# A change to a kernel

A Trainium2 kernel in raw Bass. Each change is traced through the code before it is run; then its result is given, and at the end why.

## The inputs

From the reference program:

~~~python
D_MODEL = 1024
BATCH = 1
SEQ = 256
DEPTH = 1
DEC_BATCH = 1
DEC_SEQ = 1024
PAST_LEN = 512
GRID_W = 64
N_HEADS = 8
N_KV_HEADS = 2
HEAD_DIM = 128
ROPE_THETA = 10000.0
ROT_PAIRS_PER_AXIS = HEAD_DIM // 4
Q_BLOCK = 128
GLA_HEADS = 4
GLA_DK = (D_MODEL // 2) // GLA_HEADS
GLA_DV = D_MODEL // GLA_HEADS
GLA_GATE_RANK = 16
GLA_GATE_NORM = 16.0
GLA_CHUNK = 64
N_EXPERTS = 16
EC_CAPACITY_FACTOR = 2
D_FF_EXPERT = D_MODEL
EPS = 1e-6
ATTN_Q = N_HEADS * HEAD_DIM
ATTN_KV = N_KV_HEADS * HEAD_DIM
GLA_K = GLA_HEADS * GLA_DK
GLA_V = GLA_HEADS * GLA_DV
IN_WIDTHS = (ATTN_Q, ATTN_KV, ATTN_KV, GLA_K, GLA_K, GLA_V, GLA_V, GLA_GATE_RANK, GLA_GATE_RANK, 2 * D_MODEL)
D_IN = sum(IN_WIDTHS)
kernel_name = "hybrid_diffusion_gqa_gla_ec_step"
_drawn_inputs = setup_inputs
def setup_inputs(seed: int = 0) -> dict:
    key = jax.random.key(seed)
    ks = jax.random.split(key, 40)
    nrm = lambda i, shape, s: jax.random.normal(ks[i], shape, jnp.float32) * s
    gain = lambda i, shape: 1.0 + nrm(i, shape, 0.05)
    L = DEPTH
    return {
        "x_prompt": nrm(0, (BATCH, SEQ, D_MODEL), 1.0),
        "x_sample": nrm(1, (DEC_BATCH, DEC_SEQ, D_MODEL), 1.0),
        "cache_k": nrm(2, (DEC_BATCH, L, N_KV_HEADS, PAST_LEN, HEAD_DIM), 1.0),
        "cache_v": nrm(3, (DEC_BATCH, L, N_KV_HEADS, PAST_LEN, HEAD_DIM), 1.0),
        "state_gla_fwd": nrm(4, (DEC_BATCH, L, GLA_HEADS, GLA_DK, GLA_DV), 0.5),
        "state_gla_bwd": nrm(5, (DEC_BATCH, L, GLA_HEADS, GLA_DK, GLA_DV), 0.5),
        "c": nrm(6, (DEC_BATCH, D_MODEL), 1.0),
        "c_ctx": nrm(7, (D_MODEL,), 1.0),
        "g_pre_mix": gain(8, (L, D_MODEL)),
        "g_post_mix": gain(9, (L, D_MODEL)),
        "g_pre_ffn": gain(10, (L, D_MODEL)),
        "g_post_ffn": gain(11, (L, D_MODEL)),
        "w_mod": nrm(12, (L, D_MODEL, 6 * D_MODEL), 0.5 * D_MODEL ** -0.5),
        "b_mod": nrm(13, (L, 6 * D_MODEL), 0.02),
        "w_in": nrm(14, (L, D_MODEL, D_IN), D_MODEL ** -0.5),
        "g_q": gain(15, (L, HEAD_DIM)),
        "g_k": gain(16, (L, HEAD_DIM)),
        "w_gk2_f": nrm(17, (L, GLA_GATE_RANK, GLA_K), GLA_GATE_RANK ** -0.5),
        "b_gk_f": nrm(18, (L, GLA_K), 0.1),
        "w_gk2_b": nrm(19, (L, GLA_GATE_RANK, GLA_K), GLA_GATE_RANK ** -0.5),
        "b_gk_b": nrm(20, (L, GLA_K), 0.1),
        "g_gla": gain(21, (L, GLA_DV)),
        "w_pa": nrm(22, (L, ATTN_Q, D_MODEL), ATTN_Q ** -0.5),
        "w_pg": nrm(23, (L, GLA_V, D_MODEL), GLA_V ** -0.5),
        "w_out": nrm(24, (L, D_MODEL, D_MODEL), D_MODEL ** -0.5),
        "w_router": nrm(25, (L, D_MODEL, N_EXPERTS), D_MODEL ** -0.5),
        "w1": nrm(26, (L, N_EXPERTS, D_MODEL, D_FF_EXPERT), D_MODEL ** -0.5),
        "w3": nrm(27, (L, N_EXPERTS, D_MODEL, D_FF_EXPERT), D_MODEL ** -0.5),
        "w2": nrm(28, (L, N_EXPERTS, D_FF_EXPERT, D_MODEL), D_FF_EXPERT ** -0.5),
    }
def setup_inputs(seed=0):
    import zlib
    import numpy as np
    out = dict(_drawn_inputs(seed))
    spreads = {}
    factors = {'state_gla_fwd': 8.0, 'state_gla_bwd': 4.52, 'g_post_ffn': 4.166, 'g_q': 4.767}
    for name, (base, spread) in spreads.items():
        noise = np.random.default_rng([zlib.crc32(name.encode()), seed]).standard_normal(out[name].shape)
        drawn = base * np.exp(spread * noise) if base else spread * noise
        out[name] = __import__('jax').numpy.asarray(drawn.astype(out[name].dtype))
    for name, factor in factors.items():
        out[name] = (out[name] * factor).astype(out[name].dtype)
    return out
~~~

## The kernel

This version passes the check below. Parts that the changes do not touch are left out, as marked.

~~~python
from contextlib import ExitStack
import concourse.bass as bass
from concourse import mybir
F32 = mybir.dt.float32
F32R = mybir.dt.float32r
U32 = mybir.dt.uint32
I32 = mybir.dt.int32
ALU = mybir.AluOpType
ACT = mybir.ActivationFunctionType
AX = mybir.AxisListType.X
ds = bass.ds
P = 128
D = 1024
KD = D // P
N_CTX, N_LAT, N_PAST = 256, 1024, 512
T_CTX, T_LAT = N_CTX // P, N_LAT // P
NT = T_CTX + T_LAT
# ... lines 18 to 20 left out
GH, DK, DV, RANK, CHUNK = 4, 128, 256, 16, 64
# ... lines 22 to 29 left out
BANK = 512
# ... lines 31 to 36 left out
class Chain:
    def __init__(self, eng, sem):
        self.eng, self.sem, self.n, self.off = eng, sem, 0, None
    def at(self, n):
        return n if self.off is None else self.off + n
    def __call__(self, ins):
        self.n += 1
        ins.then_inc(self.sem, 1)
        self.eng.wait_ge(self.sem, self.at(self.n))
# ... lines 46 to 51 left out
def build_program(nc, x_prompt, x_sample, cache_k, cache_v, state_gla_fwd, state_gla_bwd, c, c_ctx,
# ... lines 53 to 57 left out
    with ctx:
        sems = {}
        def S(name):
            if name not in sems:
                sems[name] = ctx.enter_context(nc.semaphore(name))
            return sems[name]
        def sb(name, shape, dt=F32):
            return ctx.enter_context(nc.sbuf_tensor(name, shape, dt))
        ps = ctx.enter_context(nc.psum_tensor("ps", [P, 8 * BANK], F32))
# ... lines 67 to 75 left out
        ident = sb("ident", [P, P])
# ... lines 77 to 87 left out
        ggT = sb("ggT", [P, 2])
# ... lines 89 to 92 left out
        with nc.sbuf_tensor("WK", [P, WORK_N], F32) as WK:
# ... lines 94 to 107 left out
        def work(n, at=None):
            if at is not None:
                used[0] = at
            o = used[0]
            used[0] += n
            assert used[0] <= WORK_N, used[0]
            return WK[:, o:o + n]
# ... lines 115 to 166 left out
        def begin(eng, me, k):
            for e in ("pe", "act", "dve", "pool"):
                if e != me:
                    eng.wait_ge(stage_done[e], k)
        def end(eng, me, stages=1):
            eng.drain().then_inc(stage_done[me], stages)
# ... lines 173 to 262 left out
        def pe_front(pe):
# ... lines 264 to 307 left out
                    pe.wait_ge(S("tile_split"), min(n - 1, NT))
# ... lines 309 to 341 left out
        def act_front(act, ch):
            act.dma_start(ident[:, :], k_ident).then_inc(S("bias_landed"), 16)
# ... lines 344 to 351 left out
            def square_x(t):
# ... lines 353 to 355 left out
                act.activation(sq_t, x_t[t % 3], ACT.Square, accum_out=ss1[:, t:t + 1]).then_inc(S("x_sumsq"), 1)
# ... lines 357 to 390 left out
            for n, (u, t) in enumerate(qkv_steps):
# ... lines 392 to 400 left out
                act.activation(sqk[:, 0:w], bank(b, w), ACT.Square).then_inc(S("qk_squared"), 1)
# ... lines 402 to 411 left out
                        act.activation(kT[0][:, g, 0:N_PAST], bank(6 + g), ACT.Copy).then_inc(S("tile_high"), 1)
# ... lines 413 to 441 left out
        def dve_front(dve, ch):
# ... lines 443 to 474 left out
                                  kT[0][:, :, cols].bitcast(F32), ALU.subtract).then_inc(S("tile_split"), 1)
# ... lines 476 to 482 left out
            for n, (u, t) in enumerate(qkv_steps):
# ... lines 484 to 489 left out
                if n == max(late) + 3:
                    ch(dve.tensor_tensor(G1[:, :, :], modT[:, 16:24, :], g(1), ALU.mult))
                    ch(dve.scalar_tensor_tensor(A2[:, :, :], modT[:, 32:40, :], 1.0, g(2), ALU.add, ALU.mult))
# ... lines 493 to 497 left out
                ch(dve.tensor_reduce(ssq[:, 0:H], sqk[:, 0:w].rearrange("p (h d) -> p h d", h=H), AX, ALU.add))
# ... lines 499 to 503 left out
                dve.tensor_scalar(varq[:, 0:H], ssq[:, 0:H], 1.0 / HD, EPS, ALU.mult, ALU.add).then_inc(S("qk_var"), 1)
# ... lines 505 to 512 left out
                if t >= T_CTX:
# ... lines 514 to 524 left out
                    m = dve.tensor_tensor(r[:, :, :, 1], t1, t2, ALU.add)
# ... lines 526 to 533 left out
                        dve.wait_ge(S("tile_high"), g_ + 1)
                        m = dve.tensor_tensor(kT[1][:, g_, 0:N_PAST], bank(6 + g_), kT[0][:, g_, 0:N_PAST].bitcast(F32), ALU.subtract)
                    m.then_inc(S("tile_split"), 1)
            end(dve, "dve", 3)
        Pb = [work(1536, at=0)] + [work(1536)]
# ... lines 539 to 548 left out
        def over_tiles(eng, tile):
            for T in range(T_CTX + 1):
                tile(T)
            with eng.Fori(T_CTX + 1, LAST) as T:
# ... lines 553 to 558 left out
        def pool_attn(pool, ch):
            begin(pool, "pool", 3)
# ... lines 561 to 565 left out
                    pool.wait_ge(S("tile_high"), T * HKV + (HKV + g + 1))
# ... lines 567 to 570 left out
        def pe_attn(pe):
            begin(pe, "pe", 3)
            def scores(T, k):
                nk, k0, _ = tile_plan(T)
# ... lines 575 to 586 left out
            def turn(T, k):
# ... lines 588 to 590 left out
                for b in range(nk):
                    m = pe.transpose(ps[:, sset(k) + at[b]:sset(k) + at[b] + P], Pb[k % 2][:, b * P:(b + 1) * P], ident[:, :])
# ... lines 593 to 595 left out
            def weigh(T, q, part, plan):
                nk, _, v0 = plan
# ... lines 598 to 623 left out
        def dve_attn(dve, ch):
            begin(dve, "dve", 3)
# ... lines 626 to 665 left out
        def act_attn(act, ch):
            begin(act, "act", 3)
            def exps(T, k):
# ... lines 669 to 671 left out
                act.activation(Pb[b][:, 0:w], ps[:, sset(k):sset(k) + w], ACT.Exp, bias=nmx[:, b:b + 1],
                               scale=SCALE, accum_out=sma[:, b:b + 1]).then_inc(S("probs_ready"), 1)
# ... lines 674 to 690 left out
                    .then_inc(S("tile_high"), 1)
# ... lines 692 to 721 left out
        def merge(u0, branch, tag, k_stage, add):
# ... lines 723 to 727 left out
                return hT[:, :, t * P:(t + 1) * P] if v % 2 == 0 else branch(t)
            def gate_tile(t, cb):
# ... lines 730 to 737 stand in the diff
                    if m >= 4:
                        pv, pt = steps_m[m - 4]
                        pe.wait_ge(S("gates_made" if pv % 2 == 0 else "tiles_merged"), n0 + (pv // 2) * NT + pt + 1)
                    for k in range(KD):
                        if t == 0:
                            pe.wait_ge(S("weights_split"), w0 + v * KD + k + 1)
                        for n, (a, b) in enumerate(((high, high), (high, low), (low, high))):
                            i = pe.matmul(bank(m % 4), Tsplit[a][:, m % 2, k, :], Wsplit[b][:, k, :], start=(k == 0 and n == 0), stop=(k == KD - 1 and n == 2))
                        if t == NT - 1 and k < KD - 1:
                            i.then_inc(S("weights_chunk_used"), 1)
# ... lines 748 to 753 stand in the diff
                    if k < KD - 1:
# ... lines 755 to 762 stand in the diff
                    act.activation(Tsplit[0][:, m % 2, :, :], stationary(m), ACT.Copy).then_inc(S("tile_high"), 1)
                def weights_high(v):
                    u = u0 + v
                    act.wait_ge(w_full[slot[u]], w_ready[u])
                    for k in range(KD):
                        chunk_free(act, v, k)
# ... lines 769 to 775 stand in the diff
                        weights_high(v + 1)
                    if v % 2 == 0:
                        act.wait_ge(S("merge_tile_done"), m0 + m + 1)
                        if add and v:
                            act.wait_ge(S("tiles_merged"), n0 + NT)
                        dst = bank(4 + t - KD) if add and t >= KD else gate_tile(t, v // 2)
                        act.activation(dst, bank(m % 4), ACT.Sigmoid).then_inc(S("gates_made"), 1)
                    elif add and t in (3, 4):
                        act.wait_ge(S("tiles_merged"), n0 + (v // 2) * NT + (t - 2))
# ... lines 785 to 792 stand in the diff
                    dve.wait_ge(S("tile_high"), high0 + m + 1)
                    dve.tensor_tensor(Tsplit[1][:, m % 2, :, :], stationary(m), Tsplit[0][:, m % 2, :, :].bitcast(F32), ALU.subtract).then_inc(S("tile_split"), 1)
                def weights_low(v):
                    u = u0 + v
                    dve.wait_ge(w_full[slot[u]], w_ready[u])
                    for k in range(KD):
                        chunk_free(dve, v, k)
                        dve.wait_ge(S("weights_high"), w0 + v * KD + k + 1)
                        dve.tensor_tensor(Wsplit[1][:, k, :], Wslot[slot[u]][:, k, :], Wsplit[0][:, k, :].bitcast(F32), ALU.subtract).then_inc(S("weights_split"), 1)
# ... lines 802 to 807 stand in the diff
                        weights_low(v + 1)
                    if v % 2 == 1:
                        cb = v // 2
                        dve.wait_ge(S("gates_made"), n0 + cb * NT + t + 1)
                        dve.wait_ge(S("merge_tile_done"), m0 + m + 1)
                        if add and t >= KD:
                            dve.wait_ge(S("gates_moved"), 2 * cb + t - KD + 1)
                        dst, gate = mix[:, t, cb * BLK:(cb + 1) * BLK], gate_tile(t, cb)
                        if add:
                            ch(dve.tensor_tensor(gate, gate, bank(m % 4), ALU.mult))
                            i = dve.tensor_tensor(dst, dst, gate, ALU.add)
                        else:
                            i = dve.tensor_tensor(dst, gate, bank(m % 4), ALU.mult)
                        i.then_inc(S("tiles_merged"), 1)
                end(dve, "dve")
            return pe_merge, act_merge, dve_merge
        def pool_idle(k):
            def f(pool, ch):
                begin(pool, "pool", k)
# ... lines 827 to 829 left out
        pe_ma, act_ma, dve_ma = merge(ma_u, lambda t: attn_out[:, t, :, :], 0, 4, False)
        def sp_ma(sp):
            begin(sp, "sp", 4)
# ... lines 833 to 837 left out
        wg = R2[0:33, 3 * 2 * N_TOK + N_TOK:3 * 2 * N_TOK + N_TOK + 2 * GH * DK].rearrange("p (r n) -> p r n", r=2)
        NCH = 3
        CH = ((T_CTX * P, 512), (T_CTX * P + 512, 512), (0, 256))
# ... lines 841 to 847 stand in the diff
        kdT = [spare[:, s, :].rearrange("p (d n) -> p d n", d=2) for s in range(2)]
        am = spare[:, 2:4, :]
        amc = [spare[:, 4 + s, :].rearrange("p (s n) -> p s n", s=2) for s in range(2)]
        on = [spare[:, 6 + s, :] for s in range(2)]
        dec = st[:, 0:4 * NT].rearrange("p (d c) -> p d c", d=2)
        gst = st[:, 52:64]
# ... lines 854 to 856 left out
        NI = len(pairs)
# ... lines 858 to 860 left out
        def slot_of(i, d_):
            return int(pairs[i][d_] > pairs[i][1 - d_])
# ... lines 863 to 865 left out
        FRESH = [i for i in range(NI) if all(t not in pairs[q] for q in range(i) for t in pairs[i])]
        NF = len(FRESH)
        done_in = {t: max(i for i in range(NI) if t in pairs[i]) for t in range(NT)}
        v_order, r_order = [], []
        for i in range(NI):
            v_order += [t for t in pairs[i] if t not in v_order]
            r_order += [t for t in pairs[i] if done_in[t] == i]
        v_step = {0: (2, 3), 1: (4, 5), 2: (6, 7), 3: (8,), 4: (9,)}
        r_step = {5: (0, 1), 6: (2, 3), 7: (4, 5), 8: (6, 7), 9: (8,), 10: (9,)}
        finished = {i: [n for n, t in enumerate(r_order) if done_in[t] == i] for i in range(NI)}
        TAIL = finished[NI - 1]
        def raw_out(h):
            return R2[:, h * 2 * N_TOK:(h + 1) * 2 * N_TOK].rearrange("p (a t n) -> p t a n", a=2, t=NT)
        def sp_gla(sp):
            begin(sp, "sp", 5)
# ... lines 881 to 885 left out
            for h in range(GH):
                if h:
                    sp.wait_ge(S("tile_out"), h * NI)
                    sp.wait_ge(S("ctx_state_stored"), 32 * h)
                for d_, src in ((0, state_gla_fwd), (1, state_gla_bwd)):
                    sp.dma_start(Sst[d_][0], src[0, 0, h]).then_inc(S("state_landed"), 16)
                if h + 1 < GH:
                    for u in (gla_u + 2 * h + 2, gla_u + 2 * h + 3):
                        load_unit(sp, u)
                else:
                    load_unit(sp, mb_u)
# ... lines 897 to 904 stand in the diff
                m.then_inc(S("low_rank_done"), 1)
            pe.wait_ge(S("low_rank_kept"), 3)
            pe.wait_ge(S("gate_weights_landed"), 64)
            def gate(h, n):
# ... lines 909 to 911 left out
                elif h:
                    pe.wait_ge(S("state_moved"), h * 2 * NI)
                for d_ in range(2):
                    m = pe.matmul(ps[:, (4 + d_) * BANK:(4 + d_) * BANK + w], wg[0:33, d_, h * DK:(h + 1) * DK], gkT[0:33, c0:c0 + w], start=True, stop=True)
                m.then_inc(S("gate_logits"), 1)
            def query_key(h, n, a):
# ... lines 918 to 920 left out
                if n == 0 and h:
                    pe.wait_ge(S("intra_masked") if a == 0 else S("kd_kept"), h * NF if a == 0 else h * NI)
                if n == 1 and h:
                    pe.wait_ge(S("r_used"), h * NT - 1 + a)
# ... lines 925 to 930 left out
            def values(h, m_):
# ... lines 932 to 936 left out
                gemm(pe, bank(2 + m_ % 2, DV), lambda q: hT[:, q, t * P:(t + 1) * P], gla_u % 2, DV, 2 * DK).then_inc(S("v_done"), 1)
            def gates_r(h, n):
                t = r_order[n]
# ... lines 940 to 943 left out
                else:
                    pe.wait_ge(S("r_used"), h * NT + n - 1)
                gemm(pe, bank(2 + n % 2, DV), lambda q: hT[:, q, t * P:(t + 1) * P], (gla_u + 1) % 2, DV).then_inc(S("r_done"), 1)
            def turn_keys(h, i):
                pe.wait_ge(S("k_gated"), h * NCH + (3 if i == 0 else max(part_of(t) for t in pairs[i]) + 1))
                if i:
                    pe.wait_ge(S("kd_kept"), h * NI + i)
                for d_ in range(2):
                    t = pairs[i][d_]
                    m = pe.transpose(ps[:, BANK + d_ * P:BANK + (d_ + 1) * P], kDec[d_][:, t * P:(t + 1) * P], ident[:, :])
                m.then_inc(S("kd_turned"), 1)
            def intra(h, i):
# ... lines 956 to 958 left out
                else:
                    pe.wait_ge(S("intra_masked"), h * NF + f)
                for s_, t in enumerate(pairs[i]):
                    for d_ in range(2):
                        o = (2 * s_ + d_) * P
                        m = pe.matmul(ps[:, o:o + P], KE[d_][:, t * P:(t + 1) * P], QE[d_][:, t * P:(t + 1) * P], start=True, stop=True)
                m.then_inc(S("intra_done"), 1)
            def out(h, i):
                if i == 0:
                    pe.wait_ge(S("state_landed"), h * 32 + 32)
                if i in FRESH:
                    pe.wait_ge(S("intra_summed"), h * NF + FRESH.index(i) + 1)
                if h or i:
                    pe.wait_ge(S("out_kept"), h * NI + i)
                pe.wait_ge(S("state_moved"), h * 2 * NI + 2 * i + 1)
                for d_ in range(2):
                    t = pairs[i][d_]
                    o = 6 * BANK + slot_of(i, d_) * DV
                    if i in FRESH:
                        pe.matmul(ps[:, o:o + DV], amc[FRESH.index(i) % 2][:, d_, :], vg[:, t, :], start=True, stop=False, skip_group_check=True)
                    for x in range(2):
                        c_ = chunks_of[d_][x]
                        rows = slice(c_ * CHUNK, (c_ + 1) * CHUNK)
                        m = pe.matmul(ps[rows, o:o + DV], QE[d_][:, t * P + c_ * CHUNK:t * P + (c_ + 1) * CHUNK], Sst[d_][(2 * i + x) % 3],
                                      start=(i not in FRESH), stop=(x == 1 or i not in FRESH), skip_group_check=True)
                m.then_inc(S("tile_out"), 1)
            def chunk_kv(h, i):
                pe.wait_ge(S("kd_kept"), h * NI + i + 1)
# ... lines 987 to 989 left out
                else:
                    pe.wait_ge(S("state_moved"), h * 2 * NI + 2 * i)
                for x in range(2):
                    for d_ in range(2):
                        t, c_ = pairs[i][d_], chunks_of[d_][x]
                        rows = slice(c_ * CHUNK, (c_ + 1) * CHUNK)
                        o = (4 + c_) * BANK + d_ * DV
# ... lines 997 to 1011 stand in the diff
                if j in r_step and part < len(r_step[j]):
                    gates_r(h, r_step[j][part])
            for h in range(GH):
# ... lines 1015 to 1020 left out
                if h:
                    turn_out(h - 1, TAIL[0])
                query_key(h, 1, 1)
                if h:
                    turn_out(h - 1, TAIL[1])
# ... lines 1026 to 1029 left out
                for j in range(NI + 1):
                    if j < NI:
# ... lines 1032 to 1036 left out
                    if turned:
                        turn_out(h, turned[0])
                    if j >= 1:
                        out(h, j - 1)
                    fill(h, j, 1)
                    if turned:
# ... lines 1043 to 1050 stand in the diff
            for n, (c0, w) in enumerate(((0, 512), (512, 512), (1024, 256))):
                act.wait_ge(S("low_rank_done"), n + 1)
# ... lines 1053 to 1076 left out
            def keep_keys(h, i):
                act.wait_ge(S("kd_turned"), h * NI + i + 1)
                if i >= 2:
                    act.wait_ge(S("chunk_kv"), 2 * (h * NI + i - 1))
                act.activation(kdT[i % 2], ps[:, BANK:BANK + 2 * P].rearrange("p (d n) -> p d n", d=2), ACT.Copy).then_inc(S("kd_kept"), 1)
            def keep_values(h, m_):
                act.wait_ge(S("v_done"), h * NT + m_ + 1)
                act.activation(vg[:, v_order[m_], :], bank(2 + m_ % 2, DV), ACT.Copy).then_inc(S("v_kept"), 1)
                if m_ == NT - 1:
                    act.sem_inc(w_free[gla_u % 2], 1)
            def swish_gate(h, n):
                g = h * NT + n
                act.wait_ge(S("r_done"), g + 1)
                if g >= 4:
                    act.wait_ge(S("gated_out"), g - 3)
                ch(act.activation(rs[n % 4], bank(2 + n % 2, DV), ACT.Exp, scale=-1.0))
                ch(act.activation(rs[n % 4], rs[n % 4], ACT.Ln, bias=1.0))
                act.activation(rs[n % 4], rs[n % 4], ACT.Exp, scale=-1.0).then_inc(S("r_gated"), 1)
# ... lines 1095 to 1106 stand in the diff
                if j in r_step and part < len(r_step[j]):
                    swish_gate(h, r_step[j][part])
            for h in range(GH):
                softplus(h, 0)
                if h:
                    for n in TAIL:
                        square(h - 1, n)
# ... lines 1114 to 1120 left out
                for j in range(NI + 1):
                    if j < NI:
                        keep_keys(h, j)
                    fill(h, j, 0)
# ... lines 1125 to 1132 stand in the diff
            ch(pool.memset(gkT[32:33, :], 1.0))
            pool.memset(wg[:, :, :], 0.0).then_inc(S("gla_cleared"), 1)
            ch(pool.memset(carry[:, :], 1.0))
            pool.memset(carry[:, 0::CHUNK], 0.0).then_inc(S("gla_cleared"), 1)
            for g in range(GH * NT):
                c = g % 2
                pool.wait_ge(S("out_squared"), g + 1)
                if g >= 2:
                    pool.wait_ge(S("gated_out"), g - 1)
                ch(pool.tensor_scalar(gst[:, 2 + c:3 + c], gst[:, c:c + 1], 1.0 / DV, EPS, ALU.mult, ALU.add))
                pool.tensor_tensor(gst[:, 4 + c:5 + c], gst[:, 2 + c:3 + c], mhalf[:, 0:1], ALU.pow).then_inc(S("out_rstd"), 1)
            pool.wait_ge(S("ctx_state_stored"), 32 * GH)
            end(pool, "pool")
        def dve_gla(dve, ch):
            begin(dve, "dve", 5)
            ch(dve.memset(am, 0.0))
            dve.wait_ge(S("gla_cleared"), 2)
            def sums(h, n):
# ... lines 1151 to 1157 left out
                ch(dve.tensor_tensor_scan(gA[:, 0, cols], carry[:, 0:w], gB[:, 0, cols], 0.0, ALU.mult, ALU.add))
                ch(dve.tensor_tensor_scan(gA[:, 1, cols], carry[:, 0:w], gB[:, 1, cols], 0.0, ALU.mult, ALU.add))
# ... lines 1160 to 1163 left out
                dve.tensor_tensor(gB[:, 1, cols], gC[:, 1, cols], gB[:, 1, cols], ALU.add).then_inc(S("sums_ready"), 1)
# ... lines 1165 to 1177 left out
            def masked(h, i):
                f = FRESH.index(i)
                dve.wait_ge(S("intra_done"), h * NF + f + 1)
                dve.copy_predicated(am, keep[:, :].unsqueeze(1).broadcast_to([P, 2, 2 * P]), bank(0).rearrange("p (s n) -> p s n", s=2)).then_inc(S("intra_masked"), 1)
                dve.wait_ge(S("intra_masked"), h * NF + f + 1)
                dve.tensor_tensor(amc[f % 2], am[:, :, 0:P], am[:, :, P:2 * P], ALU.add).then_inc(S("intra_summed"), 1)
                dve.wait_ge(S("intra_summed"), h * NF + f + 1)
            def states(h, i):
                if i == 0:
                    dve.wait_ge(S("state_landed"), h * 32 + 32)
                else:
                    dve.wait_ge(S("tile_out"), h * NI + i)
                dve.wait_ge(S("chunk_kv"), 2 * (h * NI + i + 1))
                for x in range(2):
                    if i + x >= 1:
                        dve.wait_ge(S("state_moved"), h * 2 * NI + 2 * i + x)
                    for d_ in range(2):
                        s_, c_ = 2 * i + x, chunks_of[d_][x]
                        at = 2 * pairs[i][d_] + c_
                        if i == T_LAT - 1 and x == 1:
                            m = dve.memset(Sst[d_][(s_ + 1) % 3], 0.0)
                        else:
                            m = dve.scalar_tensor_tensor(Sst[d_][(s_ + 1) % 3], Sst[d_][s_ % 3], dec[:, d_, at:at + 1],
                                                         ps[:, (4 + c_) * BANK + d_ * DV:(4 + c_) * BANK + (d_ + 1) * DV], ALU.mult, ALU.add)
                        if d_ == 0:
                            ch(m)
                    m.then_inc(S("state_moved"), 1)
            def keep_out(h, i):
                dve.wait_ge(S("tile_out"), h * NI + i + 1)
                dst = raw_out(h)[:, tiles_of(i), :, :]
                src = bank(6).rearrange("p (s a n) -> p s a n", s=2, a=2)
                if i not in FRESH:
                    dve.wait_ge(S("out_kept"), h * NI + i)
                    m = dve.tensor_tensor(dst, dst, src, ALU.add)
                else:
                    m = dve.tensor_copy(dst, src)
                m.then_inc(S("out_kept"), 1)
            def swish(h, n):
                g = h * NT + n
# ... lines 1217 to 1236 stand in the diff
                    for n in TAIL:
                        finish(h - 1, n)
# ... lines 1239 to 1241 left out
                if h:
                    keep_finished(h - 1, TAIL[0])
                gated(h, 1)
                if h:
                    keep_finished(h - 1, TAIL[1])
                gated(h, 2)
                for j in range(NI + 1):
# ... lines 1249 to 1253 left out
                    if turned:
                        keep_finished(h, turned[0])
# ... lines 1256 to 1259 left out
                    if turned:
                        keep_finished(h, turned[1])
                    if j in r_step and len(r_step[j]) > 1:
# ... lines 1263 to 1274 stand in the diff
                    sp.wait_ge(S("tiles_merged"), 4 * NT)
                load_unit(sp, u)
# ... lines 1277 to 1281 left out
        G1b = [work(D, at=0)] + [work(D)]
        xr = [work(D) for _ in range(2)]
        x1b = [work(D) for _ in range(2)]
        xh = [work(D) for _ in range(2)]
        sqo = work(D)
        h2T = [work(D).rearrange("p (k t) -> p k t", k=KD) for _ in range(2)]
# ... lines 1288 to 1291 left out
        def pe_bcast(pe, n, b):
# ... lines 1293 to 1295 left out
            for k in range(4):
                m = pe.matmul(ps[:, b * BANK + k * P:b * BANK + (k + 1) * P], colb[:, k, :], ident[:, :], start=True, stop=True)
# ... lines 1298 to 1300 left out
        def sp_out(sp):
            begin(sp, "sp", 7)
# ... lines 1303 to 1317 left out
        def pe_out(pe):
            begin(pe, "pe", 7)
            def mix_turn(t):
# ... lines 1321 to 1325 left out
                for k in range(KD):
                    m = pe.transpose(ps[:, 4 * BANK + k * P:4 * BANK + (k + 1) * P], mix[:, t, k * P:(k + 1) * P], ident[:, :])
# ... lines 1328 to 1343 left out
            def turn(t):
# ... lines 1345 to 1350 left out
                for k in range(KD):
                    m = pe.transpose(ps[:, 4 * BANK + k * P:4 * BANK + (k + 1) * P], xh[t % 2][:, k * P:(k + 1) * P], ident[:, :])
# ... lines 1353 to 1363 left out
            def turn_aff(t):
# ... lines 1365 to 1367 left out
                pe.transpose(ps[0:NE, 7 * BANK:7 * BANK + P], aff[:, t % 2, :], ident[:, :]).then_inc(S("aff_turned"), 1)
# ... lines 1369 to 1388 left out
        def act_out(act, ch):
            begin(act, "act", 7)
# ... lines 1391 to 1398 left out
            def square_mix(t):
                act.wait_ge(S("out_done"), 2 * t + 2)
                for cb in range(2):
                    ch(act.activation(sqo[:, cb * BLK:(cb + 1) * BLK], bank(2 * (t % 2) + cb), ACT.Square, accum_out=so[:, cb:cb + 1]))
                act.sem_inc(S("mix_squared"), 1)
            def square_x1(t):
                act.wait_ge(S("x1_made"), t + 1)
                act.activation(sqo[:, :], x1b[t % 2], ACT.Square, accum_out=so[:, 2:3]).then_inc(S("x1_squared"), 1)
# ... lines 1407 to 1416 left out
            def soft(t):
                act.wait_ge(S("router_max"), t + 1)
                act.activation(aff[:, t % 2, :], bank(6, NE), ACT.Exp, bias=so[:, 8:9], accum_out=so[:, 9:10]).then_inc(S("router_exp"), 1)
# ... lines 1420 to 1444 left out
        def pool_out(pool, ch):
            begin(pool, "pool", 7)
# ... lines 1447 to 1452 left out
        def dve_out(dve, ch):
            begin(dve, "dve", 7)
# ... lines 1455 to 1471 left out
            def residual(t):
                j = kind_of(t)
                dve.wait_ge(S("mix_squared"), t + 1)
                ch(dve.tensor_tensor(so[:, 3:4], so[:, 0:1], so[:, 1:2], ALU.add))
                ch(dve.tensor_scalar(so[:, 4:5], so[:, 3:4], 1.0 / D, EPS, ALU.mult, ALU.add))
# ... lines 1477 to 1485 left out
                dve.tensor_tensor(x1b[t % 2], x1b[t % 2], xr[t % 2], ALU.add).then_inc(S("x1_made"), 1)
                dve.wait_ge(S("x1_made"), t + 1)
            def normal(t):
                dve.wait_ge(S("x1_squared"), t + 1)
                ch(dve.tensor_scalar(so[:, 5:6], so[:, 2:3], 1.0 / D, EPS, ALU.mult, ALU.add))
# ... lines 1491 to 1496 left out
            def keep_h2(t):
# ... lines 1498 to 1501 left out
                for k in range(4, 8):
                    ch(dve.tensor_scalar(h2T[t % 2][:, k, :], ps[:, 4 * BANK + k * P:4 * BANK + (k + 1) * P],
                                         A2[:, k, j:j + 1], modT[:, 24 + k, j:j + 1], ALU.mult, ALU.add))
# ... lines 1505 to 1551 left out
        def best_eight(dve, ch, kind, r):
            _, lo, hi, at, cap = kinds[kind]
# ... lines 1554 to 1559 left out
        def dve_topk(dve, ch):
# ... lines 1561 to 1575 left out
        def pe_topk(pe):
# ... lines 1577 to 1599 left out
        def act_topk(act, ch):
# ... lines 1601 to 1715 left out
        def pe_moe(pe):
# ... lines 1717 to 1739 left out
            def turn_ctx(e):
                pe.wait_ge(S("ctx_kept"), e + 1)
                for m_ in range(4):
                    o = 5 * BANK + m_ * P
                    m = pe.transpose(ps[:, o:o + P], ctx_up[:, m_ * P:(m_ + 1) * P], ident[:, :])
# ... lines 1745 to 1748 left out
                    pe.wait_ge(S("tile_split"), X_LOW + x_split(e))
# ... lines 1750 to 1754 left out
                        pe.wait_ge(S("tile_split"), X_LOW + hid_split(e, q // 2))
# ... lines 1756 to 1797 left out
        def act_moe(act, ch):
            begin(act, "act", 9)
# ... lines 1800 to 1815 left out
                act.activation(x_parts[0], xf, ACT.Copy).then_inc(S("tile_high"), 1)
# ... lines 1817 to 1819 left out
                act.activation(hid_parts[0][:, 4 * h:4 * h + 4, :], src, ACT.Copy).then_inc(S("tile_high"), 1)
# ... lines 1821 to 1884 left out
        def dve_moe(dve, ch):
            begin(dve, "dve", 9)
            def keep_slots(e):
                dve.wait_ge(S("slots_turned"), 2 * slots_before(e) + 2)
                for k in range(4, 8):
                    o = 6 * BANK + k * P
                    ch(dve.tensor_scalar(xf[:, k, :], ps[:, o:o + P], A2[:, k, 1:2], modT[:, 24 + k, 1:2], ALU.mult, ALU.add))
                dve.sem_inc(S("slots_kept_dve"), 1)
            def keep_ctx_slots(g):
                dve.wait_ge(S("slots_turned"), 2 * ctx_slots_before(g) + 2)
                for k in range(4, 8):
                    src = ps[:, 6 * BANK + k * P:6 * BANK + (k + 1) * P].rearrange("p (e c) -> p e c", e=GE)
                    ch(dve.tensor_scalar(xc[:, :, k, :], src, A2[:, k, 0:1], modT[:, 24 + k, 0:1], ALU.mult, ALU.add))
                dve.sem_inc(S("slots_kept_dve"), 1)
            def x_low(e):
                dve.wait_ge(S("tile_high"), X_HIGH + x_split(e))
                dve.tensor_tensor(x_parts[1], xf, x_parts[0].bitcast(F32), ALU.subtract).then_inc(S("tile_split"), 1)
            def hid_low(e, h):
                dve.wait_ge(S("tile_high"), X_HIGH + hid_split(e, h))
                src = bank(6 + h).rearrange("p (k c) -> p k c", k=4)
                ks = slice(4 * h, 4 * h + 4)
                dve.tensor_tensor(hid_parts[1][:, ks, :], src, hid_parts[0][:, ks, :].bitcast(F32), ALU.subtract).then_inc(S("tile_split"), 1)
# ... lines 1907 to 1947 left out
        sqf = work(D, at=64)
        landed_before = [0] * 3 + [NT // 2] * 2
        sf_, vf, rf = st[:, 0:10], st[:, 10:20], st[:, 20:30]
        def sp_final(sp):
            begin(sp, "sp", 10)
# ... lines 1953 to 1958 left out
            sp.wait_ge(S("ctx_state_stored"), 32 * GH)
            sp.wait_ge(S("new_k_stored"), 16 * 2 * HKV * T_CTX)
        def pe_final(pe):
            begin(pe, "pe", 10)
            end(pe, "pe")
        def act_final(act, ch):
            begin(act, "act", 10)
            for t in range(NT):
                act.wait_ge(S(f"rows_landed{t // 2}"), 16 * (landed_before[t // 2] + 1))
                act.activation(sqf, ff[:, t, :], ACT.Square, accum_out=sf_[:, t:t + 1]).then_inc(S("x_sumsq"), 1)
                act.wait_ge(S("x_sumsq"), NT + t + 1)
            end(act, "act")
        def pool_final(pool, ch):
            begin(pool, "pool", 10)
            for t in range(NT):
                pool.wait_ge(S("x_sumsq"), NT + t + 1)
                ch(pool.tensor_scalar(vf[:, t:t + 1], sf_[:, t:t + 1], 1.0 / D, EPS, ALU.mult, ALU.add))
                pool.tensor_tensor(rf[:, t:t + 1], vf[:, t:t + 1], mhalf[:, 0:1], ALU.pow).then_inc(S("x_rstd"), 1)
            end(pool, "pool")
        def dve_final(dve, ch):
            begin(dve, "dve", 10)
            dve.wait_ge(S("x1_back"), 16)
            for t in range(NT):
                j = kind_of(t)
                dve.wait_ge(S("x_rstd"), NT + t + 1)
                ch(dve.scalar_tensor_tensor(ff[:, t, :], ff[:, t, :], rf[:, t:t + 1], G2b[j], ALU.mult, ALU.mult))
# ... lines 1985 to 1993 stand in the diff
        def _(sp):
# ... lines 1995 to 1997 left out
        def _(pe):
            for f in STAGES_PE:
                f(pe)
        @block.scalar
        def _(act):
            ch = Chain(act, S("act_chain"))
            for f in STAGES_ACT:
                f(act, ch)
        @block.vector
        def _(dve):
            ch = Chain(dve, S("dve_chain"))
            for f in STAGES_DVE:
                f(dve, ch)
        @block.gpsimd
        def _(pool):
# ... lines 2013 to 2018 left out
_OUTS = [(1, N_CTX, D), (1, N_LAT, D), (1, 1, HKV, N_CTX, HD), (1, 1, HKV, N_CTX, HD), (1, 1, GH, DK, DV), (1, 1, GH, DK, DV)]
# ... lines 2020 to 2023 left out
    upto, after = i[:, None] <= i[None, :], i[:, None] > i[None, :]
    since, before = i[:, None] >= i[None, :], i[:, None] < i[None, :]
# ... lines 2026 to 2051 left out
~~~

## The check

Each version is built for the chip and then run in the instruction-level simulator with its race detector on. The run must end, and the outputs must be finite and agree with the reference within bounds. A version can fail by a data race, a semaphore race, a deadlock, NaN or inf, wrong values, a read of memory that it has not written, or a refusal by the build. The simulator fills memory that was never written with NaN and refuses most reads of bytes that still belong to an earlier tile.

## Change 1, to the kernel above

~~~diff
--- before.py
+++ after.py
@@ -730,8 +730,9 @@
                 if not add:
                     return mix[:, t, cb * BLK:(cb + 1) * BLK]
                 return Wslot[sig_slot][:, t % KD, :]
-            def pe_merge(pe):
-                begin(pe, "pe", k_stage)
+            def pe_merge(pe, behind=()):
+                if not add:
+                    begin(pe, "pe", k_stage)
                 high, low = 0, 1
                 for m, (v, t) in enumerate(steps_m):
                     pe.wait_ge(S("tile_split"), low0 + m + 1)
@@ -748,6 +749,8 @@
                     i.then_inc(S("merge_tile_done"), 1)
                     if t == 0:
                         pe.sem_inc(w_free[slot[u0 + v]], 1)
+                    if 1 <= m <= len(behind):
+                        behind[m - 1](pe)
                 end(pe, "pe")
             def chunk_free(eng, v, k):
                 if v >= 1:
@@ -755,8 +758,9 @@
                         eng.wait_ge(S("weights_chunk_used"), c0 + (v - 1) * (KD - 1) + k + 1)
                     else:
                         eng.wait_ge(S("merge_tile_done"), m0 + v * NT)
-            def act_merge(act, ch):
-                begin(act, "act", k_stage)
+            def act_merge(act, ch, behind=None):
+                if not add:
+                    begin(act, "act", k_stage)
                 def tile_high(m):
                     if m >= 2:
                         act.wait_ge(S("merge_tile_done"), m0 + m - 1)
@@ -769,7 +773,13 @@
                         act.activation(Wsplit[0][:, k, :], Wslot[slot[u]][:, k, :], ACT.Copy).then_inc(S("weights_high"), 1)
                 tile_high(0)
                 weights_high(0)
+                if behind:
+                    behind(act)
                 for m, (v, t) in enumerate(steps_m):
+                    if add and (v, t) == (0, KD - 2):
+                        act.wait_ge(S("gated_out_turned"), GH * NT)
+                    if add and (v, t) == (0, NT - 1):
+                        act.wait_ge(S("gated_out_kept"), GH * NT)
                     if m + 1 < len(steps_m):
                         tile_high(m + 1)
                     if t == NT - 1 and v < 3:
@@ -785,8 +795,9 @@
                         act.wait_ge(S("gates_made"), n0 + (v // 2 + 1) * NT)
                         act.activation(gate_tile(KD + t - 3, v // 2), bank(4 + t - 3), ACT.Copy).then_inc(S("gates_moved"), 1)
                 end(act, "act")
-            def dve_merge(dve, ch):
-                begin(dve, "dve", k_stage)
+            def dve_merge(dve, ch, behind=()):
+                if not add:
+                    begin(dve, "dve", k_stage)
                 def tile_low(m):
                     if m >= 2:
                         dve.wait_ge(S("merge_tile_done"), m0 + m - 1)
@@ -802,6 +813,10 @@
                 tile_low(0)
                 weights_low(0)
                 for m, (v, t) in enumerate(steps_m):
+                    if m < len(behind):
+                        behind[m](dve, ch)
+                    if add and (v, t) == (0, NT - 1):
+                        dve.wait_ge(S("gated_out_kept"), GH * NT)
                     if m + 1 < len(steps_m):
                         tile_low(m + 1)
                     if t == NT - 1 and v < 3:
@@ -841,7 +856,8 @@
         gA, gB, gC = (work(2 * N_TOK, at=n * 2 * N_TOK).rearrange("p (d t) -> p d t", d=2) for n in range(3))
         QE, KE, kDec = (gA[:, 0, :], gB[:, 1, :]), (gB[:, 0, :], gC[:, 1, :]), (gC[:, 0, :], gA[:, 1, :])
         vg = work(NT * DV, at=6 * N_TOK).rearrange("p (t n) -> p t n", t=NT)
-        Sst = [[work(DV) for _ in range(3)] for _ in range(2)]
+        sst_blocks = [work(DV) for _ in range(6)]
+        Sst = [[sst_blocks[2 * n + d_] for n in range(3)] for d_ in range(2)]
         rs = [work(DV), work(DV), gqk[:, :, :].rearrange("p a n -> p (a n)"), w_lr[:, :, :].rearrange("p a n -> p (a n)")]
         ogT = R2[:, :].rearrange("p (k t) -> p k t", k=KD)
         spare = Wslot[(gla_u + 1) % 2][:, :, DV:2 * DV]
@@ -897,8 +913,41 @@
                 sp.wait_ge(S("state_moved"), (h + 1) * 2 * NI)
                 for d_, dst in ((0, new_sf), (1, new_sb)):
                     sp.dma_start(dst[0, 0, h], Sst[d_][(2 * NI) % 3]).then_inc(S("ctx_state_stored"), 16)
+        def turn_finished(pe, h, n):
+            g = h * NT + n
+            pe.wait_ge(S("gated_out"), g + 1)
+            if g:
+                pe.wait_ge(S("gated_out_kept"), g)
+            for a in range(2):
+                o = 7 * BANK + a * P
+                m = pe.transpose(ps[:, o:o + P], on[n % 2][:, a * P:(a + 1) * P], ident[:, :])
+            m.then_inc(S("gated_out_turned"), 1)
+        def square_out(act, h, n):
+            t, g = r_order[n], h * NT + n
+            act.wait_ge(S("out_kept"), h * NI + done_in[t] + 1)
+            if g >= 2:
+                act.wait_ge(S("gated_out_turned"), g - 1)
+            act.activation(on[n % 2].rearrange("p (a n) -> p a n", a=2), raw_out(h)[:, t, :, :], ACT.Square,
+                           accum_out=gst[:, n % 2:n % 2 + 1]).then_inc(S("out_squared"), 1)
+        def finish_out(dve, h, n):
+            t, g, c = r_order[n], h * NT + n, n % 2
+            dve.wait_ge(S("out_rstd"), g + 1)
+            dve.wait_ge(S("r_used"), g + 1)
+            dve.scalar_tensor_tensor(on[c].rearrange("p (a n) -> p a n", a=2), raw_out(h)[:, t, :, :], gst[:, 4 + c:5 + c],
+                                     rs[n % 4].rearrange("p (a n) -> p a n", a=2), ALU.mult, ALU.mult).then_inc(S("gated_out"), 1)
+        def keep_turned_out(dve, ch, h, n):
+            t, g = r_order[n], h * NT + n
+            dve.wait_ge(S("gated_out_turned"), g + 1)
+            for a in range(2):
+                o = 7 * BANK + a * P
+                m = dve.tensor_scalar(ogT[:, 2 * h + a, t * P:(t + 1) * P], ps[:, o:o + P], ggT[:, a:a + 1], None, ALU.mult)
+                if a == 0:
+                    ch(m)
+            m.then_inc(S("gated_out_kept"), 1)
         def pe_gla(pe):
             begin(pe, "pe", 5)
+            def turn_out(h, n):
+                turn_finished(pe, h, n)
             for n, (c0, w) in enumerate(((0, 512), (512, 512), (1024, 256))):
                 for k in range(KD):
                     m = pe.matmul(ps[0:32, n * BANK:n * BANK + w], w_lr[:, k, :], hT[:, k, c0:c0 + w], start=(k == 0), stop=(k == KD - 1))
@@ -997,15 +1046,6 @@
                         m = pe.matmul(ps[:, o:o + DV], kdT[i % 2][rows, d_, :], vg[rows, t, :], start=True, stop=True)
                         if x == 1:
                             m.then_inc(S("chunk_kv"), 1)
-            def turn_out(h, n):
-                g = h * NT + n
-                pe.wait_ge(S("gated_out"), g + 1)
-                if g:
-                    pe.wait_ge(S("gated_out_kept"), g)
-                for a in range(2):
-                    o = 7 * BANK + a * P
-                    m = pe.transpose(ps[:, o:o + P], on[n % 2][:, a * P:(a + 1) * P], ident[:, :])
-                m.then_inc(S("gated_out_turned"), 1)
             def fill(h, j, part):
                 if j in v_step and part < len(v_step[j]):
                     values(h, v_step[j][part])
@@ -1043,8 +1083,6 @@
                         turn_out(h, turned[1])
                     if j < NI:
                         chunk_kv(h, j)
-            for n in TAIL:
-                turn_out(GH - 1, n)
             end(pe, "pe")
         def act_gla(act, ch):
             begin(act, "act", 5)
@@ -1095,12 +1133,7 @@
                 if n == NT - 1:
                     act.sem_inc(w_free[(gla_u + 1) % 2], 1)
             def square(h, n):
-                t, g = r_order[n], h * NT + n
-                act.wait_ge(S("out_kept"), h * NI + done_in[t] + 1)
-                if g >= 2:
-                    act.wait_ge(S("gated_out_turned"), g - 1)
-                act.activation(on[n % 2].rearrange("p (a n) -> p a n", a=2), raw_out(h)[:, t, :, :], ACT.Square,
-                               accum_out=gst[:, n % 2:n % 2 + 1]).then_inc(S("out_squared"), 1)
+                square_out(act, h, n)
             def fill(h, j, part):
                 if j in v_step and part < len(v_step[j]):
                     keep_values(h, v_step[j][part])
@@ -1125,8 +1158,6 @@
                     fill(h, j, 1)
                     for n in finished.get(j - 2, ()):
                         square(h, n)
-            for n in TAIL:
-                square(GH - 1, n)
             end(act, "act")
         def pool_gla(pool, ch):
             begin(pool, "pool", 5)
@@ -1217,20 +1248,9 @@
                 dve.wait_ge(S("r_gated"), g + 1)
                 dve.tensor_tensor(rs[n % 4], rs[n % 4], bank(2 + n % 2, DV), ALU.mult).then_inc(S("r_used"), 1)
             def finish(h, n):
-                t, g, c = r_order[n], h * NT + n, n % 2
-                dve.wait_ge(S("out_rstd"), g + 1)
-                dve.wait_ge(S("r_used"), g + 1)
-                dve.scalar_tensor_tensor(on[c].rearrange("p (a n) -> p a n", a=2), raw_out(h)[:, t, :, :], gst[:, 4 + c:5 + c],
-                                         rs[n % 4].rearrange("p (a n) -> p a n", a=2), ALU.mult, ALU.mult).then_inc(S("gated_out"), 1)
+                finish_out(dve, h, n)
             def keep_finished(h, n):
-                t, g = r_order[n], h * NT + n
-                dve.wait_ge(S("gated_out_turned"), g + 1)
-                for a in range(2):
-                    o = 7 * BANK + a * P
-                    m = dve.tensor_scalar(ogT[:, 2 * h + a, t * P:(t + 1) * P], ps[:, o:o + P], ggT[:, a:a + 1], None, ALU.mult)
-                    if a == 0:
-                        ch(m)
-                m.then_inc(S("gated_out_kept"), 1)
+                keep_turned_out(dve, ch, h, n)
             for h in range(GH):
                 sums(h, 0)
                 if h:
@@ -1263,12 +1283,31 @@
                         swish(h, r_step[j][1])
                     for n in finished.get(j - 2, ()):
                         finish(h, n)
-            for n in TAIL:
-                finish(GH - 1, n)
-            for n in TAIL:
-                keep_finished(GH - 1, n)
             end(dve, "dve")
         pe_mb, act_mb, dve_mb = merge(mb_u, lambda t: ogT[:, :, t * P:(t + 1) * P], 1, 6, True)
+        def pe_gla_mb(pe):
+            pe.wait_ge(S("intra_masked"), GH * NF)
+            pe.wait_ge(S("kd_kept"), GH * NI)
+            pe.wait_ge(S("r_used"), GH * NT)
+            def turn_last(n):
+                return lambda eng: turn_finished(eng, GH - 1, n)
+            pe_mb(pe, [turn_last(n) for n in TAIL])
+        def act_gla_mb(act, ch):
+            act.wait_ge(S("tile_out"), GH * NI)
+            act.wait_ge(S("state_moved"), GH * 2 * NI)
+            def squares(eng):
+                for n in TAIL:
+                    square_out(eng, GH - 1, n)
+            act_mb(act, ch, squares)
+        def dve_gla_mb(dve, ch):
+            def first(eng, chain):
+                for n in TAIL:
+                    finish_out(eng, GH - 1, n)
+                eng.wait_ge(S("gated_out"), GH * NT)
+                eng.wait_ge(S("ctx_state_stored"), 32 * GH)
+            def keep_last(n):
+                return lambda eng, chain: keep_turned_out(eng, chain, GH - 1, n)
+            dve_mb(dve, ch, [first] + [keep_last(n) for n in TAIL])
         def sp_mb(sp):
             for u in (mb_u + 1, mb_u + 2, mb_u + 3, out_u, out_u + 1):
                 if slot[u] == sig_slot:
@@ -1985,9 +2024,9 @@
                 dve.tensor_tensor(ff[:, t, :], ff[:, t, :], x1r[:, t, :], ALU.add).then_inc(S(f"y_made{t % 2}"), 1)
             end(dve, "dve")
         STAGES_SP = [sp_front, sp_attn, sp_ma, sp_gla, sp_mb, sp_out, sp_topk, sp_moe, sp_final]
-        STAGES_PE = [pe_front, pe_attn, pe_ma, pe_gla, pe_mb, pe_out, pe_topk, pe_moe, pe_final]
-        STAGES_ACT = [act_front, act_attn, act_ma, act_gla, act_mb, act_out, act_topk, act_moe, act_final]
-        STAGES_DVE = [dve_front, dve_attn, dve_ma, dve_gla, dve_mb, dve_out, dve_topk, dve_moe, dve_final]
+        STAGES_PE = [pe_front, pe_attn, pe_ma, pe_gla, pe_gla_mb, pe_out, pe_topk, pe_moe, pe_final]
+        STAGES_ACT = [act_front, act_attn, act_ma, act_gla, act_gla_mb, act_out, act_topk, act_moe, act_final]
+        STAGES_DVE = [dve_front, dve_attn, dve_ma, dve_gla, dve_gla_mb, dve_out, dve_topk, dve_moe, dve_final]
         STAGES_POOL = [pool_front, pool_attn, pool_idle(4), pool_gla, pool_idle(6), pool_out,
                        pool_idle(8), pool_moe, pool_final]
         @block.sync
~~~

### Trace

**Step 1. Hunks, in order.**
- `pe_merge`: `begin` only when not `add`; after tile m in 1..len(behind), runs `behind[m - 1](pe)`.
- `act_merge`: `begin` conditional; `behind(act)` after `weights_high(0)`; waits on `gated_out_turned` at (0, 6) and `gated_out_kept` at (0, 9).
- `dve_merge`: `begin` conditional; `behind[m](dve, ch)` heads trip m; a `gated_out_kept` wait at (0, 9).
- `Sst`: the same six 256-column blocks, now `Sst[d][n]` = block 2n+d.
- Four shared helpers replace the local bodies: `turn_finished`, `square_out`, `finish_out`, `keep_turned_out` (bank 7, `on`, `gst`, `rs`, R2).
- The four TAIL loops leave the gla stages on PE, ACT and DVE.
- New wrappers `pe_gla_mb`, `act_gla_mb`, `dve_gla_mb`, and the stage lists.

**Step 2. Constants.** The definition of `pairs` is left out. `r_step` and the `i == T_LAT - 1` memset fit eight latent pairs plus two context pairs, giving NI = 10, FRESH of five pairs and TAIL = [8, 9]. For h = 3 the tail is g = 38 and 39. `(2 * NI) % 3` = 2, so the stored final states are `Sst[d][2]`, which are blocks 4 and 5.

**Step 3. Does PE overwrite a PSUM bank still being read?** The Trainium skill's PSUM page says two engines in one bank and quadrant at once raise an error, so each bank needs its own wait. Merge tiles use `bank(m % 4)`.
- Bank 0 was last read by `copy_predicated`: `intra_masked` >= GH*NF.
- Bank 1 was last read by `keep_keys`: `kd_kept` >= 40.
- Banks 2 and 3 were last read by `swish` on DVE, which follows ACT's `r_gated`: `r_used` >= 40. `keep_values` reads come earlier on ACT's FIFO than the last `swish_gate` reads.

Banks 4 and 5 receive ACT's gates at t = 8 and 9. Their last users are `chunk_kv` and `states`, and ACT waits `state_moved` >= 80. Bank 6 is not touched by this merge. Bank 7 holds only the tail transposes. All eight are covered.

**Step 4. Do the merge's splits overwrite live WK columns?** The placement of `Wsplit` and `Tsplit` is left out. The gla layout in view is gA, gB, gC at 0..7680, `vg` to 10240, six `Sst` blocks to 11776, `rs[0:2]` to 12288. The splits total 2·4096 + 2·2048 = 12288 columns if packed from 0, which would put `Tsplit[1]` exactly on `Sst` and `rs`. This packing is the hardest case suggested by the code.

ACT's `tile_high(0)` and `weights_high(0)` would land on gA, gB and `vg`. PE reads those in `intra`, `out` and `chunk_kv`; `act.wait_ge(S("tile_out"), GH * NI)` covers `out`, and `state_moved` >= 80 follows `chunk_kv`. Transposes of `kDec` and `intra` precede `out` in PE order, and MATMULs complete in order.

DVE's `tile_low(0)` follows `tile_high(0)`, so it inherits those waits. `Tsplit[1][:, 0]` is 1024 columns, blocks 0 to 3: `Sst[d][0]` and `Sst[d][1]`. PE has read them and DVE's last state read is counted in `state_moved` 80. Under the old block order, the d = 0 final state was block 2, so the reordering is what keeps the outgoing DMA sources, blocks 4 and 5, clear here.

`tile_low(1)` would cover blocks 4, 5 and `rs[0]`, `rs[1]`. TAIL needs `rs[8 % 4]` = `rs[0]` and `rs[9 % 4]` = `rs[1]`. Trip 0 runs `first` before `tile_low(1)`: both `finish_out` calls, then `gated_out` >= 40 and `ctx_state_stored` >= 128. That closes reads by DVE and the DMA.

**Step 5. The gate tiles and `on`.** `gate_tile(t, 0)` is `Wslot[sig_slot][:, t % 8, :]`. `sig_slot` is set in a left-out line. If it is (gla_u + 1) % 2, rows 0..1 hold `kdT`, 2..3 `am`, 4..5 `amc`, and 6..7 `on`. ACT writes gate 0 after `merge_tile_done` m0+1, so PE's reads of `kdT`, `amc` and the gate weights are complete. `am`'s last read signals `intra_summed`, which PE's `out` awaited at the last FRESH pair. Row 6 is written at m = 6, behind `gated_out_turned` >= 40, meaning PE has transposed both tail tiles. Row 7 follows.

**Step 6. Can the tail deadlock?** First trips:
- ACT: `tile_high(0)`, `weights_high(0)`; `mb_u` is loaded by `sp_gla` at h = 3. Then the square for g = 38 needs `gated_out_turned` >= 37 and g = 39 needs 38; the in-loop turns reach 38 (n = 7).
- Pool at g = 39 needs `out_squared` 40 and `gated_out` 38, both available without a later merge step.
- DVE: `tile_low(0)`, `weights_low(0)`, `first` (needs `out_rstd` 39, 40), then `tile_low(1)` after ACT's `tile_high(1)`.
- PE m = 0 needs split 1; m = 1 needs split 2, then turns g = 38 (`gated_out_kept` 38).
- DVE m = 1 keeps g = 38 on turned 39, then issues `tile_low(2)`; PE m = 2 uses it, then turns g = 39 on kept 39. DVE m = 2 keeps g = 39.

A middle trip, m = 6: ACT's wait for turned 40 depends on PE m = 2 alone. Last affected trip, m = 9: kept 40 was issued in DVE trip 2. No cycle appears. SP waits only on `state_moved` before storing, so `ctx_state_stored` 128 is reachable.

**Step 7. Does the second merge unit read unfinished `ogT`?** `steps_m` is left out; the (0, 9) tests assume v-major order. `tile_high(m + 1)` at m = 9 begins v = 1 and reads `ogT`; both ACT and DVE wait `gated_out_kept` >= 40 just before. `ogT` for h = 3 overlays `raw_out(3)` at the same columns. Each overwrite follows `gated_out_turned` for that tile, hence `gated_out`, hence the last raw read.

**Step 8. `gst` and `on` reuse across stages.** The square for g = 38 rewrites `gst[:, 0]`, whose previous Pool read belongs to g = 36; turned >= 37 implies it was gated and read. Pool's result column is guarded by `gated_out` >= g - 1. These guards moved with the bodies unchanged.

**Step 9. Semaphores without the barrier.** `tile_high` and `weights_high` come from ACT, `tile_split` and `weights_split` from DVE, `merge_tile_done` from PE. `w_free` of the `mb_u` slot has ACT then PE increments; ACT's is required before the load, and that load precedes PE's, so they are ordered. `stage_done` still gets one increment per stage: gla's `end` makes 6, merge's makes 7; `pool_idle(6)` meets 6 and `begin(…, 7)` stays exact.

**Step 10. Legality and names.** Operands are those of the old bodies. `behind[m](dve, ch)` matches lambdas of two arguments, `behind(act)` one. `pe_ma` and its peers use the empty defaults. The wrappers are called after `pe_mb` and the helpers exist.

**Step 11. Weighing.** No fault is found in the printed lines. The riskiest new access is `tile_low(1)` over the outgoing state blocks and `rs`, closed by `eng.wait_ge(S("ctx_state_stored"), 32 * GH)` after the `finish_out` calls. The remaining doubt is the unseen placement of the splits and of `sig_slot`. The forecast is a pass.

Verdict before the run: it passes the check (chance of passing: 84 in 100).

### Result

The version passed the check. It also gave the right result on a Trainium2 chip.

## Why change 1 passed

A near version failed with a data race:

~~~text
RaceCondition: Single-core race (core 0)
WRITE(tile_low) without proper synchronization with prior op READ(WK) which is DVE instruction #1427, but this WRITE is only synchronized with DVE instructions through #1417.
[cut]
~~~

From that version to this one:

~~~diff
--- before.py
+++ after.py
@@ -1304,4 +1304,5 @@
                 for n in TAIL:
                     finish_out(eng, GH - 1, n)
+                eng.wait_ge(S("gated_out"), GH * NT)
                 eng.wait_ge(S("ctx_state_stored"), 32 * GH)
             def keep_last(n):
~~~

The tightest place is DVE's trip 0. `first` runs both `finish_out` calls, and their `scalar_tensor_tensor` reads `rs[8 % 4]` and `rs[9 % 4]`, both in WK. The same trip then issues `tile_low(1)`. If the splits are packed from column 0 (their placement is not printed), `Tsplit[1][:, 1]` covers columns 11264 to 12288: state blocks 4 and 5, `rs[0]` and `rs[1]`.

The near version differs by one line, `eng.wait_ge(S("gated_out"), GH * NT)`. Without it, DVE waits on nothing that counts the `finish_out` instructions: `ctx_state_stored` follows the state stores, and `tile_high` follows ACT. The message says so: `WRITE(tile_low)` against `READ(WK)`, DVE #1427, with the write synchronized only through #1417. #1427 is likely a `finish_out` read of `rs`. Each `finish_out` increments `gated_out`, so reaching 40 counts both as complete.

The deciding rule comes from the message: program order on DVE alone does not order a read with a later overwrite. The Trainium skill's VectorE page says DRAIN does not make a same-engine read-after-write safe; it does not settle this write-after-read case.

Before the change, `keep_finished` waited on `gated_out_turned`, and `end` drained DVE before the merge. The near version on a chip: not run.

The trace in hindsight. The forecast was right. Step 4 decided it: it set `tile_low(1)` against `rs[0]`, `rs[1]` and the outgoing states, and named both waits.

Step 11 is false where it says the access over the "state blocks and `rs`" is "closed by" the `ctx_state_stored` wait. That wait covers only the stores' reads; `rs` needs `gated_out` >= 40, and the near version had the former wait and raced. Step 6 overstates that SP "waits only on `state_moved` before storing": in the same trip of its loop SP first waits on `tile_out` and on the earlier stores' `ctx_state_stored` and issues `load_unit(sp, mb_u)`. Step 8 is loose in saying that "these guards moved": Pool's `gated_out` wait stayed in `pool_gla`. Neither slip touches the forecast.

Step 2 inferred `pairs`, step 4 assumed the split packing, step 5 guessed `sig_slot`, step 7 assumed `steps_m`, and step 9 rested on the unseen `load_unit`. The pass settles that the real placement raised no fault in the check, without confirming each guess.

To carry over. When a stage barrier is removed so that the next stage reuses work memory, check every same-engine read of the old data against the first overwrite. Find a wait that proves that very read complete, or an explicit drain; a wait on another reader of nearby columns, such as the stores counted by `ctx_state_stored` here, does not cover it.
